# A change to a kernel

A Trainium2 kernel in raw Bass. Each change is traced through the code before it is run; then its result is given, and at the end why.

## The inputs

From the reference program:

~~~python
D_MODEL = 1024
BATCH = 1
SEQ = 256
DEPTH = 2
ATTN_HEADS = 8
ATTN_HEAD_DIM = 64
ATTN_WIDTH = ATTN_HEADS * ATTN_HEAD_DIM
IDX_HEADS = 4
IDX_HEAD_DIM = 64
MAX_TOPK = 256
Q_BLOCK = 128
HGRN_HEADS = 4
HGRN_KEY_DIM = 128
HGRN_VAL_DIM = 128
HGRN_F_WIDTH = HGRN_HEADS * HGRN_KEY_DIM
HGRN_WIDTH = HGRN_HEADS * HGRN_VAL_DIM
HGRN_CHUNK = 64
D_FF = -(-8 * D_MODEL // (3 * 256)) * 256
ROPE_THETA = 10000.0
EPS = 1e-6
IN_WIDTHS = (ATTN_WIDTH, ATTN_WIDTH, ATTN_WIDTH,
             IDX_HEADS * IDX_HEAD_DIM, IDX_HEAD_DIM, IDX_HEADS,
             HGRN_F_WIDTH, HGRN_F_WIDTH, HGRN_WIDTH, HGRN_WIDTH,
             D_MODEL, D_MODEL)
D_IN = sum(IN_WIDTHS)
DEPTH_2 = 1
D_MIX = D_MODEL
ATTN_WIDTH_2 = D_MIX // 2
HEAD_DIM = 64
N_HEADS = ATTN_WIDTH_2 // HEAD_DIM
CONV_WIDTH = D_MIX - ATTN_WIDTH_2
CONV_GROUPS = CONV_WIDTH // HEAD_DIM
CONV_K = 31
D_IN_2 = 3 * ATTN_WIDTH_2 + N_HEADS + 2 * CONV_WIDTH
D_FF_2 = int(math.ceil((8 * D_MODEL / 3) / 256) * 256)
def setup_inputs(seed=0):
    out = dict(first_inputs(seed))
    for name, value in second_inputs(seed + 1).items():
        if name != "x":
            out[name + "_2"] = value
    return out
def setup_inputs(seed=0):
    import zlib
    import numpy as np
    out = dict(_drawn_inputs(seed))
    spreads = {}
    factors = {'norm_mix': 4.07,
     'norm_ffn': 4.4,
     'q_norm': 8.0,
     'k_norm': 8.0,
     'hgrn_norm': 8.0,
     'hgrn_lower_bound': 6.234,
     'conv_b_2': 64.0,
     'conv_ln_g_2': 37.312,
     'conv_ln_b_2': 200.0,
     'mix_pre_g_2': 13.019,
     'mix_post_g_2': 34.224,
     'ffn_pre_g_2': 27.312,
     'ffn_post_g_2': 36.6,
     'ada_b_2': 4.0}
    for name, (base, spread) in spreads.items():
        noise = np.random.default_rng([zlib.crc32(name.encode()), seed]).standard_normal(out[name].shape)
        drawn = base * np.exp(spread * noise) if base else spread * noise
        out[name] = __import__('jax').numpy.asarray(drawn.astype(out[name].dtype))
    for name, factor in factors.items():
        out[name] = (out[name] * factor).astype(out[name].dtype)
    return out
~~~

## The kernel

This version passes the check below. Parts that the changes do not touch are left out, as marked.

~~~python
import math
from contextlib import ExitStack
import numpy as np
import concourse.bass as bass
from concourse import mybir
F32 = mybir.dt.float32
F32R = mybir.dt.float32r
I32 = mybir.dt.int32
U8 = mybir.dt.uint8
ALU = mybir.AluOpType
ACT = mybir.ActivationFunctionType
AX = mybir.AxisListType.X
P = 128
D = 1024
T = 256
NT = T // P
KC = D // P
DH = 64
H = 8
IH = 4
TOPK = 64
RH = 4
# ... lines 23 to 25 left out
CONV_K = 31
SCALE = DH ** -0.5
# ... lines 28 to 34 left out
UC = 256
# ... lines 36 to 77 left out
UNITS = plan_units()
U0 = {b: min(n for n, u in enumerate(UNITS) if u[1] == b) for b in range(3)}
UOUT = {b: min(n for n, u in enumerate(UNITS) if u[0] in ("out", "tout") and u[1] == b) for b in range(3)}
# ... lines 81 to 96 left out
NTH_NORM = {1: 0, 3: 1, 4: 2, 5: 3}
# ... lines 98 to 109 left out
    count, bank, last, out, free_at = {"act": 0, "dve": 0, "gu": 0}, 0, {}, [], []
# ... lines 111 to 134 left out
BANKS, MOD_FREE = plan_banks()
def build(nc, a, out):
    base = (nc.sbuf_base + 31) // 32 * 32
    def at(name, shape, dt, off_kb):
        return nc.alloc_sbuf_tensor_at(name, shape, dt, offset=base + int(off_kb * 1024))[:]
# ... lines 140 to 142 left out
    xT = at("xT", [P, KC, T], F32, 96)
    hh = at("h_hi", [P, KC, T], F32R, 104)
    hl = at("h_lo", [P, KC, T], F32R, 112)
    hn = at("h_norm", [P, KC, T], F32, 120)
    rel = at("rel", [P, IH, T], F32, 120)
    ytm = at("y_tm", [P, NT, 512], F32, 120)
    scr = at("scratch", [P, RH, T], F32, 124)
# ... lines 150 to 183 left out
    prT = at("probsT", [P, H, NT, P], F32, 167)
# ... lines 185 to 187 left out
    ya_h = at("ya_hi", [P, 4, T], F32R, 175)
    ya_l = at("ya_lo", [P, 4, T], F32R, 179)
# ... lines 190 to 208 left out
    cv = at("conv_acc", [P, 4, T], F32, 188)
    diag = [at(f"conv_diagonal{j}", [P, P], F32, (194, 155, 148, 124)[j // 8] + 0.5 * (j % 8)) for j in range(CONV_K)]
    yc_h = at("conv_out_hi", [P, 4, T], F32R, 148)
    yc_l = at("conv_out_lo", [P, 4, T], F32R, 155)
    sgate = at("conv_gate", [P, 2, T], F32, 192)
    lfa = at("f_abs", [8, T], F32, 152)
# ... lines 215 to 221 stand in the diff
    gain_diag = at("gain_diagonal", [P, KC, P], F32, 160)
    top = [base + 199 * 1024]
    def small(name, shape, dt=F32):
        t = nc.alloc_sbuf_tensor_at(name, shape, dt, offset=top[0])[:]
# ... lines 226 to 231 left out
    ones = small("ones", [P, P])
# ... lines 233 to 243 left out
    den = small("row_sum", [P, NT, H])
    cact = small("c_act", [P, KC])
    mod = small("mod", [P, 6, KC])
    gain = small("gain2", [P, 4, KC])
# ... lines 248 to 252 left out
    ident = con[:, 0:P]
# ... lines 254 to 259 left out
    S = [nc.alloc_psum_tensor(f"stream{i}", [P, 512], F32)[:] for i in range(4)]
    A = [nc.alloc_psum_tensor(f"steps{i}", [P, 512], F32)[:] for i in range(4)]
    sem = nc.alloc_semaphore
    class Event:
        def __init__(self, name, n=1):
            self.sem, self.n, self.seen = sem(name), n, 0
        def at(self, b, i=0):
            return self.sem, b * self.n + i + 1
        def upto(self, b):
            return self.sem, (b + 1) * self.n
# ... lines 270 to 272 left out
        def step(self):
            self.count += 1
            self.last = (self.sem, self.count)
            return self.sem, 1
        def mark(self, event):
            event.seen += 1
            self.last = (event.sem, event.seen)
            return event.sem, 1
    landed = [sem(f"raw_landed{i}") for i in range(RAW)]
    ada_landed = [sem(f"ada_landed{i}") for i in range(2)]
    split_hi, split_lo, unit_done = sem("split_hi"), sem("split_lo"), sem("unit_done")
# ... lines 284 to 286 left out
    evac = {"act": sem("evac_by_act"), "dve": sem("evac_by_dve")}
# ... lines 288 to 291 left out
    n_sq, n_ms, n_rs, n_hn, n_hi, n_lo = (Event(n, k) for n, k in (
# ... lines 293 to 301 left out
    x_turned, x_set, o_sq2, o_rs2 = Event("x_turned", 4), Event("x_tm_set", 4), Event("out_squares", 4), Event("out_rstd", 2)
# ... lines 303 to 306 left out
    evac["mod"] = ada_read.sem
# ... lines 308 to 314 left out
    a_lg, a_mx, a_ex, a_pt, a_pte, a_pv, a_y, a_yt, a_hi, a_lo = (Event(n, k) for n, k in (
        ("logits", 8), ("row_max_set", 2), ("probs_set", 2), ("probs_transposed", 6), ("probsT_set", 6),
        ("attended", 2), ("y_scaled", 2), ("y_transposed", 2), ("ya_hi_set", 2), ("ya_lo_set", 2)))
    r_k, r_m, r_lv, r_o, r_sq, r_var, r_rs, r_y, r_hi, r_lo, r_free, r_copy = (
        Event(n, k) for n, k in (
# ... lines 320 to 322 left out
    k_long, k_pack = Event("keys_decayed", 6), Event("keys_packed", 7)
    flip_set = Event("reversed_ident_set")
    r_back, r_back_set = Event("values_turned_back"), Event("values_reversed")
    r_diag, m_half = Event("diagonals_taken", 2), Event("merge_half", 2)
# ... lines 327 to 339 stand in the diff
        return UNITS[m][2]
    def unit(b, name):
        return next(m for m, u in enumerate(UNITS) if u[1] == b and u[2] == name and u[0] in ("tm", "tw", "fm"))
    def ncols(m):
# ... lines 344 to 346 left out
    def bank(m, i=0):
        return S[BANKS[m][0][i]]
    def evacuated(m):
        return evac[evac_engine(UNITS[m])], BANKS[m][2]
# ... lines 351 to 356 stand in the diff
        c = (h // 2) % 2
        return B[h % 2 + 2 * (h // 4)][:, T * c:T * c + T]
    def level_bank(i):
        return A[LEVEL_BANK[i]].rearrange("p (c q) -> p c q", c=RH)
# ... lines 361 to 367 left out
    def load_ada(sp, i):
        b, j = i // ADA_LAYER, i % ADA_LAYER
        if j == 0:
            sp.wait_ge(unit_done, UOUT[b])
# ... lines 372 to 376 left out
    def load(sp, m):
# ... lines 378 to 381 left out
        if kind == "merge":
            half = slot.rearrange("p (k n) -> p k n", n=UC)
            sp.dma_start(half[:, 0:4, :], block_cols(a["w_proj_attn"], b, c, w)).then_inc(done, 16)
            sp.dma_start(half[:, 4:8, :], block_cols(a["w_proj_hgrn"], b, c, w)).then_inc(done, 16)
# ... lines 386 to 419 left out
    def _(pe):
# ... lines 421 to 455 left out
        def stream(count, before=None, between=None):
            for _ in range(count):
# ... lines 458 to 467 left out
                for e, c in BANKS[m][1]:
                    pe.wait_ge(evac[e], c)
# ... lines 470 to 488 left out
                elif kind == "tw":
                    k0 = 0 if first_half(UNITS[m]) else 4
                    for t, k in in_order(NT, 4):
# ... lines 492 to 495 left out
                        pe.matmul(dst, h_l[:, k0 + k, ts], hi[:, k, :], start=False, stop=False)
                        mm = pe.matmul(dst, h_h[:, k0 + k, ts], lo[:, k, :], start=False, stop=k0 + k == KC - 1)
                elif kind == "merge":
                    for half in range(2):
                        mm = merge_half(m, half)
                elif kind == "down" and b == 2:
                    pe.wait_ge(*f_lo.at(b, name))
# ... lines 503 to 509 stand in the diff
                    g_h, g_l = gu_h[name % 2], gu_l[name % 2]
                    pe.wait_ge(*f_lo.at(b, name))
                    for n in range(KC):
                        for k in range(2):
                            ws = (slice(None), k, slice(P * n, P * n + P))
                            mm = three(A[n // 2][:, T * (n % 2):T * (n % 2) + T], hi[ws], lo[ws], g_h[:, k, :],
# ... lines 516 to 531 left out
        def half_unit(n):
            m = cur[0]
            if n == 0:
                pe.wait_ge(*lo_at(m))
                for e, c in BANKS[m][1]:
                    pe.wait_ge(evac[e], c)
# ... lines 538 to 545 left out
        def modulation(b, g):
            if g == 0:
                pe.wait_ge(*ones_rounded.at(b))
                pe.wait_ge(evac[MOD_FREE[b][0]], MOD_FREE[b][1])
# ... lines 550 to 567 left out
        def normed(ni, pairs=range(4)):
            return {2 * j: [n_lo.at(NTH_NORM[ni], j)] for j in pairs}
# ... lines 570 to 578 left out
        def attend(b, qt, free):
            n_s = P * (qt + 1)
            qs = slice(P * qt, P * qt + P)
            B = A
            for x in free:
                pe.wait_ge(*x)
            for n, h in enumerate(HEAD_ORDER):
                if (b, qt, n) == (2, 1, 4):
                    yield
                    pe.wait_ge(*a_lo.at(2, 0))
# ... lines 589 to 596 left out
            yield
            pe.wait_ge(*a_ex.at(b, qt))
            n_t = 0
            for h in range(H):
                for s in range(qt + 1):
                    mm = pe.transpose(B[n_t // 4][:, P * (n_t % 4):P * (n_t % 4) + P], pr[:, h, P * s:P * s + P], ident)
                    n_t += 1
# ... lines 604 to 609 stand in the diff
                    pe.wait_ge(*a_pte.at(b, (0, 2)[qt] + h // (4 // (qt + 1))))
                for s in range(qt + 1):
                    mm = pe.matmul(pv[:, DH * h:DH * h + DH], prT[:, h, s, :], v[:, s, DH * h:DH * h + DH],
                                   start=s == 0, stop=s == qt)
            mm.then_inc(a_pv.sem, 1)
            yield
# ... lines 616 to 621 left out
        def last_chunk():
            for e, c in BANKS[UOUT[2] + 3][1]:
                pe.wait_ge(evac[e], c)
# ... lines 625 to 632 left out
            yield
        def gain_rows(i):
            pe.wait_ge(*g_diag.at(i))
            if i == 0:
                pe.wait_ge(*x_set.at(0, 2))
            for c in range(KC):
                mm = pe.matmul(row_bank[i][c // 4][:, P * (c % 4):P * (c % 4) + P], ones, gain_diag[:, c, :], start=True, stop=True)
# ... lines 640 to 652 stand in the diff
            pe.wait_ge(*x_norm.at(0, half))
            pe.wait_ge(*x_scaled.at(0, half))
            for k in range(4 * half, 4 * half + 4):
                for t in range(NT):
                    mm = pe.transpose(A[k // 2][:, T * (k % 2) + P * t:T * (k % 2) + P * t + P],
                                      xn[:, 2 * t + half, P * (k % 4):P * (k % 4) + P], ident)
                if k % 2:
                    mm.then_inc(h_turned.sem, 1)
        def high_parts_first():
# ... lines 662 to 664 left out
            for e, c in BANKS[m][1]:
                pe.wait_ge(evac[e], c)
            hi = wh[m % SPL].rearrange("p (k n) -> p k n", k=KC)
            lo = wl[m % SPL].rearrange("p (k n) -> p k n", k=KC)
            for j in range(4):
                pairs = [(n, k) for n in range(2) for k in (2 * j, 2 * j + 1)]
                pe.wait_ge(*n_hi.at(NTH_NORM[5], j))
# ... lines 672 to 675 left out
                pe.wait_ge(*n_lo.at(NTH_NORM[5], j))
# ... lines 677 to 680 left out
        def feed_forward(b):
            if b == 2:
# ... lines 683 to 686 left out
                pe.wait_ge(*g_set.upto(1))
# ... lines 688 to 692 left out
            pe.wait_ge(*n_rs.at(2 * b + 1))
# ... lines 694 to 719 left out
        def mixer(b):
# ... lines 721 to 767 left out
            second = attend(b, 1, [a_lo.at(b, 0)])
# ... lines 769 to 778 left out
            pe.wait_ge(*a_lo.at(b, 1))
# ... lines 780 to 783 left out
            for i in range(8):
# ... lines 785 to 788 left out
                if i == 2 or i == 6:
                    pe.wait_ge(*(r_diag.upto(b) if i == 2 else r_free.at(b, 2)))
# ... lines 791 to 803 left out
                if i == 1:
                    pe.wait_ge(*r_diag.upto(b))
                    pe.wait_ge(*evacuated(unit(b, "hi1")))
                    pe.wait_ge(*flip_set.at(b))
                    pe.matmul(A[0][:, :], flip, v[:, 1, :], start=True, stop=True).then_inc(r_back.sem, 1)
            stream(1)
            pe.wait_ge(*r_free.upto(b))
            pe.wait_ge(*r_copy.upto(b))
# ... lines 812 to 825 left out
            stream(1, {2 * j: [g_lo.at(b, j)] for j in range(4)})
            stream(3)
            feed_forward(b)
        pe.wait_ge(*ones_set.at(0))
        mixer(0)
        mixer(1)
        pe.wait_ge(*sh_lo.at(0))
# ... lines 833 to 840 stand in the diff
        next(first)
        stream(1)
        next(first)
        stream(1)
        next(second)
        pe.wait_ge(*evacuated(unit(2, "v1")))
        next(first)
        next(taps)
        next(first)
        next(taps)
        next(second)
# ... lines 852 to 869 stand in the diff
        gain_rows(0)
        stream(2)
        gain_rows(1)
        feed_forward(2)
    @block.scalar
    def _(act):
        lane = Lane("act_lane")
# ... lines 877 to 881 left out
        def f(out_, in_, func, **kw):
            return act.activation(out_, in_, func, **kw)
        def split(m):
# ... lines 885 to 890 left out
            f(wh[m % SPL][:, 0:n], raw[m % RAW][:, 0:n], ACT.Copy).then_inc(split_hi, 1)
        def step():
            cur[0] += 1
        def split_ahead():
            split(cur[0] - 1 + SPL)
# ... lines 896 to 908 left out
        def rstd(dst, src, n, ev_in, ev_out, load=True):
# ... lines 910 to 912 left out
            f(dst, src, ACT.Ln, scale=1.0 / n, bias=eps[0:dst.shape[0], :]).then_inc(*lane.step())
            act.wait_ge(*lane.last)
            f(dst, dst, ACT.Exp, scale=-0.5).then_inc(*lane.mark(ev_out))
        def shift_hi(i):
            f(xs_h[:, :, T:T + 2], mod[:, 3 * i, :].unsqueeze(2).broadcast_to([P, KC, 2]), ACT.Copy).then_inc(*lane.mark(sh_hi))
# ... lines 918 to 927 left out
        def square(ni, j):
            f(hn[:, 2 * j:2 * j + 2, :], xT[:, 2 * j:2 * j + 2, :], ACT.Square).then_inc(*lane.mark(n_sq))
        def normed_hi(ni):
            for j in range(4):
                act.wait_ge(*n_hn.at(NTH_NORM[ni], j))
                if ni < 4:
                    f(hh[:, 2 * j:2 * j + 2, :], hn[:, 2 * j:2 * j + 2, :], ACT.Copy).then_inc(*lane.mark(n_hi))
                else:
                    for k in (2 * j, 2 * j + 1):
                        ins = f(hh[:, k, :], hn[:, k, :], ACT.Identity, bias=mod[:, 3 * (ni - 4), k:k + 1])
                        ins.then_inc(*(lane.mark(n_hi) if k % 2 else lane.step()))
        def diagonal_gains(i):
            for c in range(KC):
                ins = f(gain_diag[:, c, :], ident, ACT.Copy, scale=gain[:, 2 + i, c:c + 1])
                ins.then_inc(*(lane.mark(g_diag) if c == KC - 1 else lane.step()))
        def rows_in(i):
            for n in range(2):
                act.wait_ge(*g_row.at(i, n))
# ... lines 946 to 952 stand in the diff
            act.wait_ge(*lane.last)
            f(dst[:, t:t + 1], sums[:, 2 * t + 1:2 * t + 2], ACT.Ln, scale=1.0 / D, bias=rest[:, t:t + 1]).then_inc(*lane.step())
            act.wait_ge(*lane.last)
# ... lines 956 to 968 stand in the diff
            out_squares(1, p_part.at(0, 1))
            out_factor(0)
            out_squares(2, p_part.at(0, 2))
            x_squares(0)
            out_squares(3, (unit_done, UOUT[2] + 4))
# ... lines 974 to 977 left out
            f(rs_x, rest_x, ACT.Ln, scale=1.0 / D, bias=eps).then_inc(*lane.step())
            act.wait_ge(*lane.last)
            f(rs_x, rs_x, ACT.Exp, scale=-0.5).then_inc(*lane.mark(x_rs))
            act.wait_ge(*lane.last)
            for j in (2, 3):
                f(xn[:, j, :], x_tm[:, j, :], ACT.Copy, scale=rs_x[:, 1:2]).then_inc(*lane.mark(x_scaled))
            for j in range(4):
# ... lines 985 to 996 stand in the diff
            for j in range(4):
                out_squares(j, d_part.at(2, j) if j < 3 else (unit_done, len(UNITS)))
                if j % 2:
                    out_factor(j // 2)
        def attend(b, qt):
            n_s = P * (qt + 1)
            B = A
            act.wait_ge(*a_mx.at(b, qt))
            for h in range(H):
                scale = qsc[:, H * qt + h:H * qt + h + 1] if b < 2 else SCALE
                ins = f(pr[:, h, 0:n_s], pr[:, h, 0:n_s], ACT.Exp, scale=scale, bias=mx[:, qt, h:h + 1],
                        accum_out=den[:, qt, h:h + 1])
# ... lines 1009 to 1012 left out
            yield
            n_b = 2 * (qt + 1)
            for i in range(n_b):
                act.wait_ge(*a_pt.at(b, (0, 2)[qt] + i))
                if qt == 0:
                    dst = prT[:, 4 * i:4 * i + 4, 0, :]
                else:
# ... lines 1020 to 1025 stand in the diff
            yield
        def feed_forward(b):
            if b < 2:
                f(ones_r, ones, ACT.Copy).then_inc(*lane.mark(ones_rounded))
            for i in range(FS):
# ... lines 1031 to 1047 left out
                f(gu_h[i % 2].rearrange("p c t -> p (c t)"), gu, ACT.Copy).then_inc(f_hi.sem, 1)
                lane.last = f_hi.at(b, i)
                if b < 2 and i - 1 in ADA_STEPS:
                    for j in ADA_GROUPS[ADA_STEPS.index(i - 1)]:
# ... lines 1052 to 1055 left out
                        f(ada_h[:, j % 4, :], ada_sum[:, j % 4, :], ACT.Copy).then_inc(ada_hi, 1)
# ... lines 1057 to 1064 left out
        def mixer(b, x_ready):
# ... lines 1066 to 1115 left out
            for qt in range(NT):
# ... lines 1117 to 1120 left out
                for i in range(2):
                    src = (A[2 + i] if qt == 0 else A[i]).rearrange("p (c t) -> p c t", c=2)
                    ins = f(rel.rearrange("p (c i) t -> p i c t", i=2)[:, i, :, 0:n_s], src[:, :, 0:n_s], ACT.Relu,
                            scale=DH ** -0.5)
# ... lines 1125 to 1149 left out
            first, second = attend(b, 0), attend(b, 1)
# ... lines 1151 to 1192 left out
            for i in range(8):
# ... lines 1194 to 1217 left out
                else:
                    f(AT[:, :, 2, :], level_bank(i), ACT.Copy).then_inc(*lane.mark(r_copy))
# ... lines 1220 to 1222 left out
            for i in range(2):
                act.wait_ge(*r_o.at(b, i))
                f(scr[:, 2 * i:2 * i + 2, :].rearrange("p c t -> p (c t)"), A[2 + i], ACT.Square).then_inc(*lane.mark(r_sq))
            act.preload_act_table_set("natural_log_exp_and_others")
            halves = [rso[:, 2 * i:2 * i + 2, :].rearrange("p c t -> p (c t)") for i in range(2)]
            for i in range(2):
                act.wait_ge(*r_var.at(b, i))
                f(halves[i], A[i], ACT.Ln, scale=1.0 / P, bias=eps).then_inc(*lane.step())
            act.wait_ge(*lane.last)
            for i in range(2):
                f(halves[i], halves[i], ACT.Exp, scale=-0.5).then_inc(*lane.mark(r_rs))
            tick()
            unit_in()
            f(gb[:, 6:8, :], b2(here()), ACT.Copy).then_inc(*emptied())
            act.wait_ge(*r_y.at(b))
            f(yh_h, scr, ACT.Copy).then_inc(*lane.mark(r_hi))
# ... lines 1239 to 1241 left out
            for j in range(4):
                tick()
                act.wait_ge(*g_mix.at(b, j))
                f(hh[:, 2 * j:2 * j + 2, :].rearrange("p c t -> p (c t)"), mixa[j % 2], ACT.Copy).then_inc(*lane.mark(g_hi))
            for j in range(4):
                step()
                act.wait_ge(*evacuated(UOUT[b] + j))
# ... lines 1249 to 1267 left out
        rstd(rs, A[0][:, 0:T], D, n_ms.at(4), n_rs)
        def diagonals(n):
            for j in range(8 * n, min(8 * n + 8, CONV_K)):
                o = COLS["conv_w"][0] + CONV_K * 3 + j
                ins = f(diag[j], ident, ACT.Copy, scale=par[:, o:o + 1])
                ins.then_inc(*(lane.mark(c_diag) if j in (7, 15, 23, CONV_K - 1) else lane.step()))
        tick()
        normed_hi(4)
        shifted_in(sgate, here(), ACT.Sigmoid, v_sig)
        tick(2)
        act.preload_act_table_set("natural_log_exp_and_others")
        unit_in()
        z = bank(here())[0:8, 0:T]
        bf = pc("b_f")[0:8, :]
        f(lfa, z, ACT.Abs, bias=bf).then_inc(*lane.step())
        act.wait_ge(*lane.last)
        f(lfa, lfa, ACT.Exp, scale=-1.0).then_inc(*lane.step())
        act.wait_ge(*lane.last)
        f(lfa, lfa, ACT.Ln, bias=1.0).then_inc(*lane.mark(c_f))
# ... lines 1287 to 1292 left out
        f(qa[DH:DH + H], ident[DH:DH + H, DH:DH + H].unsqueeze(2).broadcast_to([H, H, T]), ACT.Copy).then_inc(*lane.step())
        act.wait_ge(*c_cum.at(0))
        f(ka[DH:DH + H], lfa.unsqueeze(1).broadcast_to([H, H, T]), ACT.Copy, scale=-1.0 / SCALE).then_inc(*lane.mark(c_rows))
        act.wait_ge(*n_lo.upto(NTH_NORM[4]))
        for i, dst in enumerate((qa, ka)):
            for j in range(2):
                step()
                unit_in()
                for n in range(2):
                    ins = f(dst[0:DH, 4 * j + n:4 * j + 4:2, :], b2(here())[DH * n:DH * n + DH], ACT.Copy)
                    ins.then_inc(*(emptied() if n else lane.step()))
# ... lines 1304 to 1309 stand in the diff
            step()
            unit_in()
            f(v[:, :, UC * j:UC * j + UC], b2(here()), ACT.Copy).then_inc(*emptied())
            if j == 0:
                next(first)
                diagonals(3)
            split_ahead()
        next(first)
        next(second)
# ... lines 1319 to 1334 stand in the diff
            act.wait_ge(*lane.last)
            f(yc_h[:, c, :], cv[:, c, :], ACT.Copy).then_inc(*lane.mark(c_hi))
        diagonal_gains(0)
        tick()
# ... lines 1339 to 1348 left out
    def _(dve):
        lane = Lane("dve_lane")
        cur = [0]
        tt, ts_, stt = dve.tensor_tensor, dve.tensor_scalar, dve.scalar_tensor_tensor
# ... lines 1353 to 1362 left out
        def step():
            cur[0] += 1
        def split_ahead(behind=(0,)):
            for n in behind:
                split(cur[0] - 1 + SPL - n)
# ... lines 1368 to 1378 left out
        def fold(j, squares, done):
            dve.wait_ge(*squares)
            tt(hn[:, 2 * j, :], hn[:, 2 * j, :], hn[:, 2 * j + 1, :], ALU.add).then_inc(*lane.mark(done))
        def shift_lo(i):
            dve.wait_ge(*sh_hi.at(i))
            tt(xs_l[:, :, T:T + 2], mod[:, 3 * i, :].unsqueeze(2).broadcast_to([P, KC, 2]),
               xs_h[:, :, T:T + 2].bitcast(F32), ALU.subtract).then_inc(*lane.mark(sh_lo))
# ... lines 1386 to 1462 left out
        def qk(b, i, x):
# ... lines 1464 to 1469 left out
            tt(x, x, rot, ALU.add).then_inc(*lane.step())
            dve.wait_ge(*qk_rs.at(b, 0))
            ts_(qsc, qsc, SCALE, None, ALU.mult).then_inc(*lane.step())
# ... lines 1473 to 1475 left out
            tt(x3, x3, qss[:, i, :].unsqueeze(2).broadcast_to([P, NT * H, DH]), ALU.mult).then_inc(*lane.mark(qk_rot))
        def select(b, qt):
# ... lines 1478 to 1481 left out
            for h in range(IH):
                w = iwh[:, qt, h:h + 1]
                if h == 0:
                    ts_(sc, rel[:, h, 0:n_s], w, None, ALU.mult).then_inc(*lane.step())
# ... lines 1486 to 1490 left out
            stt(sc, seen, -NEG, sc, ALU.add, ALU.add).then_inc(*lane.step())
# ... lines 1492 to 1501 left out
            ts_(sel[:, qt, 0:n_s], sc, TAKEN, None, ALU.is_equal).then_inc(*lane.step())
            dve.wait_ge(*lane.last)
            stt(sel[:, qt, 0:n_s], sel[:, qt, 0:n_s], -NEG, seen, ALU.mult, ALU.add).then_inc(*lane.mark(s_sel))
            yield
        def attend(b, qt, bias):
            n_s = P * (qt + 1)
            B = A
            if qt:
                dve.wait_ge(*a_pt.at(b, 1))
            for n, h in enumerate(HEAD_ORDER):
# ... lines 1512 to 1515 left out
                dve.tensor_tensor_reduce(pr[:, h, 0:n_s], logit_bank(B, h)[:, 0:n_s], bias,
                                            1.0, TAKEN, ALU.add, ALU.max, mx[:, qt, h:h + 1]).then_inc(*lane.step())
# ... lines 1518 to 1520 left out
            else:
                ts_(mx[:, qt, :], mx[:, qt, :], -SCALE, None, ALU.mult).then_inc(*lane.mark(a_mx))
            yield
# ... lines 1524 to 1530 stand in the diff
            yield
            dve.wait_ge(*a_hi.at(b, qt))
            src = (B[3] if qt == 0 else B[1]).rearrange("p (c q) -> p c q", c=4)
            qs = slice(P * qt, P * qt + P)
            tt(ya_l[:, :, qs], src, ya_h[:, :, qs].bitcast(F32), ALU.subtract).then_inc(*lane.mark(a_lo))
            yield
# ... lines 1537 to 1539 left out
        def longer_blocks(i):
            first, second = halves(blk[i], 1)
            tt(blk[i + 1].unsqueeze(3), first, second, ALU.mult).then_inc(*lane.step())
        def longer_decay(b, i):
# ... lines 1544 to 1551 left out
            tt(k1, k1, ahead.unsqueeze(3).broadcast_to([P, RH, n, h]), ALU.mult).then_inc(*lane.step())
            if i < 6:
                tt(k2, k2, behind.unsqueeze(3).broadcast_to([P, RH, n, h]), ALU.mult).then_inc(*lane.mark(k_long))
            dve.wait_ge(*r_lv.at(b, 2 + i))
            tt(q2, q2, first.broadcast_to([P, RH, T // (2 * h), h]), ALU.mult).then_inc(*lane.mark(r_m))
        def take(b, i):
            h = 2 ** i
            dve.wait_ge(*(r_free.at(b, i - 1) if i else r_diag.upto(b)))
# ... lines 1560 to 1563 left out
        def sum_ada(i):
# ... lines 1565 to 1567 left out
            ts_(acc, w[:, 0, :], cact[:, 0:1], None, ALU.mult).then_inc(*lane.step())
# ... lines 1569 to 1572 left out
        def feed_forward(b):
            if b < 2:
                dve.wait_ge(*cact_set.at(0))
            for i in range(FS):
# ... lines 1577 to 1579 left out
                if late:
                    if i == 0:
                        dve.wait_ge(*n_rs.at(2 * b + 1))
# ... lines 1583 to 1615 left out
        def mixer(b):
# ... lines 1617 to 1658 left out
            first, second = attend(b, 0, sel[:, 0, 0:P]), attend(b, 1, sel[:, 1, :])
# ... lines 1660 to 1786 left out
        def setup_lb():
# ... lines 1788 to 1806 left out
            ts_(oml, lbs, -1.0, 1.0, ALU.mult, ALU.add).then_inc(*lane.mark(lb_set))
        def setup_rope():
# ... lines 1809 to 1819 left out
            for t in range(NT):
                ts_(ang[:, t, :], inv, posf[:, t:t + 1], None, ALU.mult).then_inc(*lane.step())
            for i, (dst, turn, add) in enumerate(((sinT[:, :, 32:64], 0.0, 0.0), (cosT[:, :, 0:32], 0.25, math.pi / 2))):
                k, r = rope_w[:, 1 + 2 * i], rope_w[:, 2 + 2 * i]
                dve.wait_ge(*lane.last)
                ts_(k, ang, 1 / two_pi, turn, ALU.mult, ALU.add).then_inc(*lane.step())
                dve.wait_ge(*lane.last)
                ts_(k, k, magic, magic, ALU.add, ALU.subtract).then_inc(*lane.step())
                src = ang
                for p_ in parts:
                    dve.wait_ge(*lane.last)
                    stt(r, k, -p_, src, ALU.mult, ALU.add).then_inc(*lane.step())
                    src = r
                dve.wait_ge(*lane.last)
                ts_(r, r, add, math.pi * (1 - 1e-7), ALU.add, ALU.min).then_inc(*lane.step())
# ... lines 1835 to 1837 left out
        def setup_tables():
            dve.wait_ge(*rope_trig.at(0))
            dve.tensor_copy(cosT[:, :, 32:64], cosT[:, :, 0:32]).then_inc(*lane.step())
            ts_(sinT[:, :, 0:32], sinT[:, :, 32:64], -1.0, None, ALU.mult).then_inc(*lane.step())
            dve.wait_ge(*lane.last)
        dve.memset(ones, 1.0).then_inc(*lane.mark(ones_set))
# ... lines 1844 to 1848 left out
        dve.wait_ge(*n_rs.at(4))
# ... lines 1850 to 1852 left out
        dve.memset(upad[:, :, 0:CONV_K - 1], 0.0).then_inc(*lane.step())
        ts_(vis, vis, -NEG, None, ALU.add).then_inc(*lane.step())
        def conv(taps, chunks):
            for j in taps:
                for c in chunks:
                    o = COLS["conv_w"][0] + CONV_K * c + j
                    w, src = par[:, o:o + 1], upad[:, c, j:j + T]
                    if j == 0:
                        ts_(cv[:, c, :], src, w, pc("conv_b", c), ALU.mult, ALU.add).then_inc(*lane.step())
# ... lines 1862 to 1868 stand in the diff
        dve.wait_ge(*v_sig.at(0))
        for c in range(2):
            ins = stt(upad[:, c, CONV_K - 1:PADW], cv[:, 2 + c, :], sbias[:, 1, c:c + 1], sgate[:, c, :], ALU.add, ALU.mult)
            ins.then_inc(*(lane.mark(v_set) if c else lane.step()))
        dve.wait_ge(*lane.last)
        conv(range(0, 1), (0, 1))
        split_ahead()
# ... lines 1876 to 1879 left out
        dve.wait_ge(*c_f.at(0))
        ts_(lfm, bank(m)[0:8, 0:T], pc("b_f")[0:8, :], 0.0, ALU.add, ALU.min).then_inc(*emptied())
        dve.wait_ge(*lane.last)
        tt(lfm, lfm, lfa, ALU.subtract).then_inc(*lane.step())
        dve.wait_ge(*lane.last)
        for t in range(NT):
            s = slice(P * t, P * t + P)
            dve.tensor_tensor_scan(lfa[:, s], ones[0:8, :], lfm[:, s], lfa[:, P * t - 1:P * t] if t else 0.0,
                                      ALU.mult, ALU.add).then_inc(*(lane.mark(c_cum) if t else lane.step()))
# ... lines 1889 to 1903 left out
        first, second = (attend(2, qt, vis[:, T - P * (qt + 1):T]) for qt in range(NT))
# ... lines 1905 to 1907 left out
        next(second)
        next(first)
        conv(range(18, 22), (2,))
        next(first)
        conv(range(22, 26), (2,))
        next(second)
# ... lines 1914 to 1928 stand in the diff
        for c in range(4):
            dve.wait_ge(*c_hi.at(0, c))
            tt(yc_l[:, c, :], cv[:, c, :], yc_h[:, c, :].bitcast(F32), ALU.subtract).then_inc(*lane.mark(c_lo))
        def gained_out(i, j):
            dve.wait_ge(*g_set.at(i, j % 2))
            dve.wait_ge(*o_sq2.at(i, j))
            tt(yg[:, j, :], A[j], gain_row[i][:, j % 2, :], ALU.mult).then_inc(*lane.step())
# ... lines 1936 to 1943 left out
        dve.wait_ge(*x_set.upto(0))
# ... lines 1945 to 1951 left out
        tt(rest_x, sum_x[:, 0:4:2], sum_x[:, 1:4:2], ALU.add).then_inc(*lane.mark(x_ms2))
        dve.wait_ge(*x_rs.at(0))
        for j in range(2):
            ts_(xn[:, j, :], x_tm[:, j, :], rs_x[:, 0:1], None, ALU.mult).then_inc(*lane.mark(x_norm))
# ... lines 1956 to 1967 stand in the diff
        low(0)
        low(1)
        affine(3)
        low(2)
        low(3)
        split_ahead()
# ... lines 1974 to 2030 left out
~~~

## The check

Each version is built for the chip and then run in the instruction-level simulator with its race detector on. The run must end, and the outputs must be finite and agree with the reference within bounds. A version can fail by a data race, a semaphore race, a deadlock, NaN or inf, wrong values, a read of memory that it has not written, or a refusal by the build. The simulator fills memory that was never written with NaN and refuses most reads of bytes that still belong to an earlier tile.

## Change 1, to the kernel above

~~~diff
--- before.py
+++ after.py
@@ -215,7 +215,8 @@
     lfm = at("f_min", [8, T], F32, 153)
     y2 = at("y2", [P, KC, T], F32, 128)
     ytmp = at("y2_term", [P, 2, T], F32, 136)
-    x_tm = at("x_tm", [P, 4, 512], F32, 128)
+    x_tm = xT.rearrange("p (j c) t -> p j (c t)", j=4)
+    hn2 = at("h_norm_third", [P, KC, T], F32, 128)
     yg = at("y_gained", [P, 4, 512], F32, 136)
     gain_row = [at("mixer_gain_row", [P, 2, 512], F32, 144), at("ffn_gain_row", [P, 2, 512], F32, 152)]
     xn = at("x_tm_normed", [P, 4, 512], F32, 167)
@@ -327,13 +328,15 @@
     g_sig, g_scaled = Event("gates_set", 2), Event("gates_scaled", 3)
     f_act, q_act, hg_act = Event("forget_set", 2), Event("hgrn_q_set", 2), Event("hgrn_gate_set", 2)
     g_mix, g_hi, g_lo = Event("mixed", 4), Event("mixed_hi", 4), Event("mixed_lo", 4)
+    y_pv, y_y, y_yt, y_hi, y_lo = (Event("second_" + n, 2) for n in ("attended", "y_scaled", "y_transposed", "ya_hi_set", "ya_lo_set"))
     f_gu, f_hi, f_lo = Event("gu_set", FS), Event("gu_hi_set", FS), Event("gu_lo_set", FS)
     evac["gu"] = f_gu.sem
     c_diag, c_tap, c_pe = Event("diagonals_set", 4), Event("last_chunk_summed"), Event("last_chunk_set")
+    c_fold2 = Event("conv_squares_folded")
     c_rows, v_set = Event("cum_rows_set"), Event("values_set")
-    c_f, c_cum, c_conv, c_ms, c_mu, c_cen, c_sq, c_var, c_rs, c_aff, c_act, c_hi, c_lo = (
+    c_f, c_cum, c_fold, c_ms, c_mu, c_cen, c_sq, c_var, c_rs, c_aff, c_act, c_hi, c_lo = (
         Event(n, k) for n, k in (
-            ("f_parts", 1), ("cum_set", 1), ("conv_set", 1), ("conv_sum", 1), ("conv_mean", 1),
+            ("f_parts", 1), ("cum_set", 1), ("conv_folded", 1), ("conv_sum", 1), ("conv_mean", 1),
             ("conv_centred", 1), ("conv_squares", 1), ("conv_var", 1), ("conv_rstd", 1), ("conv_affine", 4),
             ("conv_silu", 4), ("conv_hi_set", 4), ("conv_lo_set", 4)))
     def name_of(m):
@@ -351,6 +354,7 @@
     HEAD_ORDER = (0, 2, 1, 3, 4, 6, 5, 7)
     conv_bank = bank(UOUT[2] + 3)
     turn_bank = [bank(UOUT[2] + j) for j in range(3)]
+    y_bank = [A[1], turn_bank[0]]
     row_bank = [turn_bank[1:3], [turn_bank[2], conv_bank]]
     sum_x, rest_x, rs_x = den[:, 0, 4:8], den[:, 1, 2:4], mx[:, 0, 0:2]
     def logit_bank(B, h):
@@ -503,7 +507,9 @@
                     mm = turned(hi, lo, gu_h[name % 2], gu_l[name % 2], 0, name == 0, d_part if name == FS - 1 else None)
                 elif kind == "tout":
                     y_h, y_l, k0 = (ya_h, ya_l, 2 * name) if name < 2 else (yc_h, yc_l, 2 * name - 4)
-                    pe.wait_ge(*(a_lo.upto(2) if name < 2 else c_lo.at(0, k0 + 1)))
+                    if name == 0:
+                        pe.wait_ge(*a_lo.at(2, 0))
+                    pe.wait_ge(*(y_lo.at(0, name) if name < 2 else c_lo.at(0, k0 + 1)))
                     mm = turned(hi, lo, y_h, y_l, k0, name == 0, p_part if name == 3 else None)
                 elif kind == "down":
                     ready(0)
@@ -604,6 +610,27 @@
                     if n_t % 4 == 0:
                         mm.then_inc(a_pt.sem, 1)
             yield
+            if (b, qt) == (2, 1):
+                for half in range(2):
+                    for h in range(4 * half, 4 * half + 4):
+                        if h % 2 == 0:
+                            pe.wait_ge(*a_pte.at(b, 2 + h // 2))
+                        for s in range(2):
+                            mm = pe.matmul(B[2 * half][:, DH * (h - 4 * half):DH * (h - 4 * half) + DH], prT[:, h, s, :],
+                                           v[:, s, DH * h:DH * h + DH], start=s == 0, stop=s == 1)
+                    mm.then_inc(y_pv.sem, 1)
+                for half in range(2):
+                    yield
+                    if half:
+                        for e, n in BANKS[UOUT[2]][1]:
+                            pe.wait_ge(evac[e], n)
+                    pe.wait_ge(*y_y.at(0, half))
+                    for c in range(2):
+                        mm = pe.transpose(y_bank[half][:, P * c:P * c + P],
+                                          ytm[:, 1, 256 * half + P * c:256 * half + P * c + P], ident)
+                    mm.then_inc(y_yt.sem, 1)
+                yield
+                return
             pv = B[2] if qt == 0 else B[0]
             for h in range(H):
                 if h % (4 // (qt + 1)) == 0:
@@ -640,13 +667,8 @@
                 if c % 4 == 3:
                     mm.then_inc(g_row.sem, 1)
         def turn_x(j):
-            if j < 3:
-                for e, c in BANKS[UOUT[2] + j][1]:
-                    pe.wait_ge(evac[e], c)
-            else:
-                pe.wait_ge(*x_set.at(0, 0))
             for c in range(4):
-                mm = pe.transpose(turn_bank[j % 3][:, P * c:P * c + P], xT[:, 4 * (j % 2) + c, P * (j // 2):P * (j // 2) + P],
+                mm = pe.transpose(A[j][:, P * c:P * c + P], xT[:, 4 * (j % 2) + c, P * (j // 2):P * (j // 2) + P],
                                   ident)
             mm.then_inc(x_turned.sem, 1)
         def turn_h(half):
@@ -833,8 +855,15 @@
         stream(1, gained(4))
         norm_sum(4)
         stream(1)
-        stream(7, normed(4))
+        pe.wait_ge(*n_rs.at(4))
+        turn_x(0)
+        turn_x(1)
+        stream(1, normed(4))
+        turn_x(2)
+        turn_x(3)
+        stream(6)
         pe.wait_ge(*c_rows.at(0))
+        pe.wait_ge(*x_set.upto(0))
         first = attend(2, 0, [evacuated(unit(2, "k1"))])
         second = attend(2, 1, [a_pte.at(2, 1)])
         taps = last_chunk()
@@ -852,18 +881,13 @@
         next(taps)
         next(taps)
         next(second)
-        for j in range(3):
-            turn_x(j)
-        pe.wait_ge(*c_pe.at(0))
-        pe.wait_ge(*c_conv.at(0))
-        for k in range(4):
-            mm = pe.matmul(conv_bank[:, T:2 * T], ones, cv[:, k, :], start=k == 0, stop=k == 3)
+        pe.wait_ge(*c_fold.at(0))
+        mm = pe.matmul(conv_bank[:, T:2 * T], ones, hn2[:, 0, :], start=True, stop=True)
         mm.then_inc(c_ms.sem, 1)
         next(second)
-        turn_x(3)
-        pe.wait_ge(*c_sq.at(0))
-        for k in range(4):
-            mm = pe.matmul(conv_bank[:, 0:T], ones, scr[:, k, :], start=k == 0, stop=k == 3)
+        next(second)
+        pe.wait_ge(*c_fold2.at(0))
+        mm = pe.matmul(conv_bank[:, 0:T], ones, scr[:, 0, :], start=True, stop=True)
         mm.then_inc(c_var.sem, 1)
         next(second)
         stream(2)
@@ -946,7 +970,7 @@
                 f(gain_row[i][:, n, :], row_bank[i][n], ACT.Copy).then_inc(*lane.mark(g_set))
         def x_turned_in(j):
             act.wait_ge(*x_turned.at(0, j))
-            f(x_tm[:, j, :], turn_bank[j % 3], ACT.Copy).then_inc(*lane.mark(x_set))
+            f(x_tm[:, j, :], A[j], ACT.Copy).then_inc(*lane.mark(x_set))
         def row_factor(dst, sums, rest, t, event):
             act.wait_ge(*lane.last)
             f(rest[:, t:t + 1], sums[:, 2 * t:2 * t + 1], ACT.Identity, scale=1.0 / D, bias=eps).then_inc(*lane.step())
@@ -956,13 +980,13 @@
             f(dst[:, t:t + 1], dst[:, t:t + 1], ACT.Exp, scale=-0.5).then_inc(*lane.mark(event))
         def out_squares(j, ready):
             act.wait_ge(*ready)
-            f(hn[:, 2 * j:2 * j + 2, :].rearrange("p c t -> p (c t)"), A[j], ACT.Square, accum_out=den[:, 0, j:j + 1])\
+            f(hn2[:, 2 * j:2 * j + 2, :].rearrange("p c t -> p (c t)"), A[j], ACT.Square, accum_out=den[:, 0, j:j + 1])\
                 .then_inc(*lane.mark(o_sq2))
         def out_factor(t):
             row_factor(rs_t, den[:, 0, 0:4], den[:, 1, 0:2], t, o_rs2)
         def x_squares(j):
             act.wait_ge(*x2_new.at(0, j))
-            f(hn[:, 2 * j:2 * j + 2, :].rearrange("p c t -> p (c t)"), x_tm[:, j, :], ACT.Square, accum_out=sum_x[:, j:j + 1])\
+            f(hn2[:, 2 * j:2 * j + 2, :].rearrange("p c t -> p (c t)"), x_tm[:, j, :], ACT.Square, accum_out=sum_x[:, j:j + 1])\
                 .then_inc(*(lane.mark(x_sq2) if j == 3 else lane.step()))
         def mixer_out():
             out_squares(0, p_part.at(0, 0))
@@ -985,12 +1009,12 @@
                 if j == 2:
                     act.wait_ge(*h_turned.at(0, 2))
                     for k in (4, 5):
-                        f(hn[:, k, :], A[2][:, T * (k % 2):T * (k % 2) + T], ACT.Identity, scale=gain[:, 1, k:k + 1],
+                        f(hn2[:, k, :], A[2][:, T * (k % 2):T * (k % 2) + T], ACT.Identity, scale=gain[:, 1, k:k + 1],
                           bias=mod[:, 3, k:k + 1]).then_inc(*lane.step())
                     act.wait_ge(*lane.last)
                 else:
                     act.wait_ge(*n_hn.at(NTH_NORM[5], j if j < 2 else 2))
-                f(hh[:, 2 * j:2 * j + 2, :], hn[:, 2 * j:2 * j + 2, :], ACT.Copy).then_inc(*lane.mark(n_hi))
+                f(hh[:, 2 * j:2 * j + 2, :], hn2[:, 2 * j:2 * j + 2, :], ACT.Copy).then_inc(*lane.mark(n_hi))
             rows_in(1)
         def final_out():
             act.preload_act_table_set("natural_log_exp_and_others")
@@ -1020,6 +1044,13 @@
                     dst = prT[:, 2 * i:2 * i + 2, :, :].rearrange("p h s q -> p (h s) q")
                 f(dst, B[i].rearrange("p (n q) -> p n q", n=4), ACT.Copy).then_inc(*lane.mark(a_pte))
             yield
+            if (b, qt) == (2, 1):
+                for half in range(2):
+                    act.wait_ge(*y_yt.at(0, half))
+                    f(ya_h[:, 2 * half:2 * half + 2, P:2 * P], y_bank[half][:, 0:256].rearrange("p (c q) -> p c q", c=2), ACT.Copy)\
+                        .then_inc(*lane.mark(y_hi))
+                yield
+                return
             act.wait_ge(*a_yt.at(b, qt))
             src = (B[3] if qt == 0 else B[1]).rearrange("p (c q) -> p c q", c=4)
             f(ya_h[:, :, P * qt:P * qt + P], src, ACT.Copy).then_inc(*lane.mark(a_hi))
@@ -1304,6 +1335,11 @@
                 split_ahead()
                 if not (i and j):
                     diagonals(2 * i + j)
+                if i == 0:
+                    if j == 0:
+                        act.wait_ge(*x_turned.upto(0))
+                    x_turned_in(2 * j)
+                    x_turned_in(2 * j + 1)
         first, second = attend(2, 0), attend(2, 1)
         next(first)
         for j in range(2):
@@ -1319,16 +1355,13 @@
         act.wait_ge(*c_tap.at(0))
         f(cv[:, 3, :], conv_bank[:, 0:T], ACT.Identity, bias=pc("conv_b", 3)).then_inc(*lane.mark(c_pe))
         next(second)
-        for j in range(3):
-            x_turned_in(j)
         act.wait_ge(*gains_set.at(1))
         act.wait_ge(*c_ms.at(0))
         f(rs, conv_bank[:, T:2 * T], ACT.Copy, scale=1.0 / 512).then_inc(*lane.mark(c_mu))
         act.wait_ge(*c_cen.at(0))
         f(scr, cv, ACT.Square).then_inc(*lane.mark(c_sq))
-        x_turned_in(3)
+        next(second)
         rstd(rs, conv_bank[:, 0:T], 512, c_var.at(0), c_rs)
-        next(second)
         for c in range(4):
             act.wait_ge(*c_aff.at(0, c))
             f(cv[:, c, :], cv[:, c, :], ACT.Silu, bias=pc("ln_b", c)).then_inc(*lane.mark(c_act))
@@ -1524,7 +1557,22 @@
             dve.wait_ge(*a_ex.at(b, qt))
             dve.reciprocal(den[:, qt, :], den[:, qt, :]).then_inc(*lane.step())
             dve.wait_ge(*lane.last)
-            dve.wait_ge(*a_pv.at(b, qt))
+            if (b, qt) != (2, 1):
+                dve.wait_ge(*a_pv.at(b, qt))
+            if (b, qt) == (2, 1):
+                for half in range(2):
+                    dve.wait_ge(*y_pv.at(0, half))
+                    hs = slice(4 * half, 4 * half + 4)
+                    tt(ytm[:, 1, 256 * half:256 * half + 256].rearrange("p (h d) -> p h d", h=4),
+                       B[2 * half][:, 0:256].rearrange("p (h d) -> p h d", h=4),
+                       den[:, 1, hs].unsqueeze(2).broadcast_to([P, 4, DH]), ALU.mult).then_inc(*lane.mark(y_y))
+                    yield
+                for half in range(2):
+                    dve.wait_ge(*y_hi.at(0, half))
+                    tt(ya_l[:, 2 * half:2 * half + 2, P:2 * P], y_bank[half][:, 0:256].rearrange("p (c q) -> p c q", c=2),
+                       ya_h[:, 2 * half:2 * half + 2, P:2 * P].bitcast(F32), ALU.subtract).then_inc(*lane.mark(y_lo))
+                yield
+                return
             pv = B[2] if qt == 0 else B[0]
             tt(ytm[:, qt, :].rearrange("p (h d) -> p h d", h=H), pv.rearrange("p (h d) -> p h d", h=H),
                       den[:, qt, :].unsqueeze(2).broadcast_to([P, H, DH]), ALU.mult).then_inc(*lane.mark(a_y))
@@ -1862,7 +1910,7 @@
                     else:
                         dve.wait_ge(lane.sem, lane.count + 1 - len(chunks))
                         ins = stt(cv[:, c, :], src, w, cv[:, c, :], ALU.mult, ALU.add)
-                        ins.then_inc(*(lane.mark(c_conv) if j == CONV_K - 1 and c == 2 else lane.step()))
+                        ins.then_inc(*lane.step())
         step()
         shifted_evac(cv[:, 2:4, :], 1, True)
         dve.wait_ge(*lane.last)
@@ -1914,15 +1962,26 @@
         conv(range(26, CONV_K), (2,))
         step()
         split_ahead()
+        dve.wait_ge(*lane.last)
+        tt(hn2[:, 0, :], cv[:, 0, :], cv[:, 1, :], ALU.add).then_inc(*lane.step())
+        dve.wait_ge(*lane.last)
+        tt(hn2[:, 0, :], hn2[:, 0, :], cv[:, 2, :], ALU.add).then_inc(*lane.step())
+        dve.wait_ge(*lane.last)
+        dve.wait_ge(*c_pe.at(0))
+        tt(hn2[:, 0, :], hn2[:, 0, :], cv[:, 3, :], ALU.add).then_inc(*lane.mark(c_fold))
         step()
         split_ahead()
         step()
         dve.wait_ge(*c_mu.at(0))
-        dve.wait_ge(*c_pe.at(0))
         tt(cv, cv, rs.unsqueeze(1).broadcast_to([P, 4, T]), ALU.subtract).then_inc(*lane.mark(c_cen))
-        split_ahead()
+        next(second)
+        dve.wait_ge(*c_sq.at(0))
+        tt(scr[:, 0:2, :], scr[:, 0:2, :], scr[:, 2:4, :], ALU.add).then_inc(*lane.step())
+        dve.wait_ge(*lane.last)
+        tt(scr[:, 0, :], scr[:, 0, :], scr[:, 1, :], ALU.add).then_inc(*lane.mark(c_fold2))
         next(second)
         next(second)
+        split_ahead()
         dve.wait_ge(*c_rs.at(0))
         for c in range(4):
             stt(cv[:, c, :], cv[:, c, :], pc("ln_g", c), rs, ALU.mult, ALU.mult).then_inc(*lane.mark(c_aff))
@@ -1956,12 +2015,12 @@
         def affine(j):
             dve.wait_ge(*h_turned.at(0, j))
             for k in (2 * j, 2 * j + 1):
-                ins = ts_(hn[:, k, :], A[j][:, T * (k % 2):T * (k % 2) + T], gain[:, 1, k:k + 1], mod[:, 3, k:k + 1],
+                ins = ts_(hn2[:, k, :], A[j][:, T * (k % 2):T * (k % 2) + T], gain[:, 1, k:k + 1], mod[:, 3, k:k + 1],
                           ALU.mult, ALU.add)
                 ins.then_inc(*(lane.mark(n_hn) if k % 2 else lane.step()))
         def low(j):
             dve.wait_ge(*n_hi.at(NTH_NORM[5], j))
-            tt(hl[:, 2 * j:2 * j + 2, :], hn[:, 2 * j:2 * j + 2, :], hh[:, 2 * j:2 * j + 2, :].bitcast(F32), ALU.subtract)\
+            tt(hl[:, 2 * j:2 * j + 2, :], hn2[:, 2 * j:2 * j + 2, :], hh[:, 2 * j:2 * j + 2, :].bitcast(F32), ALU.subtract)\
                 .then_inc(*lane.mark(n_lo))
         affine(0)
         affine(1)
~~~

### Trace

1. Hunks in order.
- SBUF: `x_tm` becomes a view of `xT` (96–104 KB); `hn2` takes 128–136 KB, the old `x_tm` bytes.
- Events: five `y_*` events of 2, `c_fold2`; `c_conv` becomes `c_fold`.
- `y_bank = [A[1], turn_bank[0]]`.
- tout: name 0 waits `a_lo.at(2, 0)`, names 0 and 1 wait `y_lo`.
- PE attend (2,1): values in halves to A[0], A[2]; transposes to A[1], turn_bank[0].
- `turn_x`: targets A[j], waits removed, called around the first `normed(4)` unit; `x_set.upto(0)` waited before attention.
- PE tail: one matmul each for `c_ms`, `c_var`.
- ACT: `x_turned_in` reads A[j] in the q units; squares, norm 5 use `hn2`; new y branch; `next(second)` moves before `rstd`.
- DVE: y halves, plain `lane.step()` in conv, folds, moved `split_ahead`; `affine`, `low` use `hn2`.

2. Does writing `x_tm` destroy `xT` too early? `x_turned_in(0)` overwrites xT[:, 0:2], which turn_x(0) and turn_x(2) both read. ACT first does `act.wait_ge(*x_turned.upto(0))`, value 4, so all sixteen transposes are complete. DVE also reads xT to form norm 4's `hn`. `normed_hi(4)` waited `n_hn` for j = 0..3 before the q units, so those reads are over. The squares of xT were ACT's own and precede n_rs. Later users name `x_tm`, with the same shape [P, 4, 512].

3. Are A[0..3] free for turn_x? PE waits `n_rs.at(4)`. That is marked by the Exp, which waited on the Ln that read A[0][:, 0:T]. The norm's squares needed the finished xT, hence the evacuated down sums in A[1..3]. ACT reads A[j] four times. Before logits touch A, PE waits `x_set.upto(0)` = 4. Could it cycle? turn_x(3) precedes `stream(6)`, and ACT needs only x_turned there; the copies fall in q0 and q1, before k1. No cycle.

4. PE's generator `second` yields at n == 4, after logits, after transposes, then twice in the half loop and once at the end: six. Calls: one after v1's stream, one after the taps, one after two more taps, then one after `c_ms`, one right behind it, one after `c_var`. That is six, so the last transpose is issued before `stream(2)`.

5. Halves by number. a_pte has n = 6, so half 0, h = 0 waits 2*6+2+1 = 15 (A[0] evacuated), h = 2 waits 16. Half 1, h = 4 waits 17 (A[2] evacuated), h = 6 waits 18 (A[3]). A[0] cols 0:256 and A[2] cols 0:256 are thus free when written. prT heads 2i, 2i+1 come from bank i, which matches. DVE reads A[0] after y_pv 1 while PE writes A[2]; separate banks. Transposes for half 0 go to A[1], whose evacuation (16) was waited. For half 1 they go to turn_bank[0] after the BANKS waits; PE also passed `evacuated(unit(2, "v1"))`.

6. Deadlock across the three queues:
- DVE finishes max, conv, waits `c_pe`, marks `c_fold`, then waits `c_mu`.
- ACT does exp, c_pe, the four prT copies, then waits `c_ms`. PE supplies it from `c_fold`. ACT marks c_mu.
- DVE marks c_cen, then takes half 0: y_pv 1 comes from PE call 4, which needs prT copies already issued. y_y 1.
- ACT marks c_sq, waits y_yt 1, given by PE call 5 after y_y 1.
- DVE folds, marks c_fold2; PE sums c_var, then call 6 waits y_y 2.
- DVE's next call gives y_y 2 without needing y_hi. PE gives y_yt 2, ACT y_hi 2, DVE y_lo 2. Only then does ACT wait c_var, already posted.
The chain ends with no circular wait. DVE's three calls match its three new yields; ACT's one matches.

7. Does the later DVE `split_ahead` starve somebody? It still stands before the `c_rs` wait. Between its old and new place PE runs no stream unit that needs that split, and ACT's waits are y_yt and c_var, neither of which needs it either. The inner waits of split are left out; nothing printed ties them to the moved section.

8. conv_bank: `c_ms` writes cols T:2T after ACT read 0:T. PE dropped `c_pe`, yet `c_fold` is marked behind DVE's `dve.wait_ge(*c_pe.at(0))`. `c_var` writes 0:T after c_fold2, behind c_sq, behind c_cen, behind c_mu, so ACT's read of T:2T is finished. No bank meeting of two engines.

9. Fold data. `dve.wait_ge(*lane.last)` follows the conv tap 30 of chunk 2. Chunks 0 and 1 used the same lane earlier. Each in-place add waits for the one before; chunk 3 waits c_pe. Sum of four chunks times `ones` equals the old four matmuls. The squares: scr[0]+scr[2], scr[1]+scr[3], then their sum. Equal up to rounding. Both operands are fp32 SBUF and on the same partitions, legal for VectorE.

10. `hn2[:, 0, :]` is written at 128–129 KB before the second exp, earlier than the old x_tm writes. Could a live tensor lie there? Query or key operands would be safe, since DVE has passed the last logits. `pr` would not be. Its address is in left-out lines, as are those of `qa`, `ka` and `v`, so no printed line shows an overlap. Later, `out_squares(0)` overwrites hn2 only after p_part, behind PE's read.

11. tout. Name 0 waits a_lo 5 (query tile 0, all chunks) and y_lo 1 (chunks 0, 1); name 1 waits y_lo 2 (chunks 2, 3). turned writes A[0..3]: DVE's reads of A[0] and A[2] ended with y_y 2, waited by PE; A[1] was read by y_hi 1 and y_lo 1; A[3] by a_pte 18. Removed increments a_pv, a_y, a_lo for (2,1) have no printed waiter left.

12. gain_rows(0) writes turn_bank[1], turn_bank[2], whose BANKS waits left with turn_x. Are they covered? PE waited for v1's evacuation by ACT, after which q, k, v copies are complete, and stream(2) adds the waits of the first two tout units. The BANKS table itself is left out. turn_bank[0]'s readers are both ahead of y_lo 2.

13. ytm[:, 1] at 122–124 KB does not meet scr (124–128) or hn2. The second y_y reads den[:, 1, 4:8]; rest_x and out factors write den only after p_part. In norm 5, `affine`, ACT's pair 4 and 5, n_hi and `low` all name hn2 consistently; final_out's squares follow d_part, past n_lo. Six semaphores are added; the total cannot be formed from the printed lines.

14. Weighing: no fault is shown by printed lines. The riskiest new accesses are ACT overwriting xT through `x_tm`, closed by `x_turned.upto(0)` with the `n_hn` waits, and the early write of hn2[:, 0], whose neighbours are unseen. If anything fails, that early write would give a race or wrong values. The forecast is a pass.

Verdict before the run: it passes the check (chance of passing: 84 in 100).

### Result

The version passed the check. It also gave the right result on a Trainium2 chip.

## Why change 1 passed

A near version failed with a data race:

~~~text
RaceCondition: Single-core race (core 0)
WRITE(scratch_67) without proper synchronization with prior op READ(conv_diagonal24_163) which is PE instruction #6719, but this WRITE is only synchronized with PE instructions through #6710.
Prior Instruction I-7874 :  PE Matmult wait:S[diagonals_set]>=4 out=[dt.float32@stream2_set:[[512, 128], [1, 256]]] in=[dt.float32@conv_in_137_set+882:[[1144, 128], [1, 256]], dt.float32@conv_diagonal24_163_set:[[128, 128], [1, 128]]] start_tensor_calc=False stop_tensor_calc=False tile_size=(128, 128) tile_position=(0, 0) 
[cut]
~~~

From that version to this one (the hunks that bear on the fault; 10 others are left out):

~~~diff
--- before.py
+++ after.py
@@ -880,5 +883,5 @@
         next(second)
         pe.wait_ge(*c_fold.at(0))
-        mm = pe.matmul(conv_bank[:, T:2 * T], ones, scr[:, 0, :], start=True, stop=True)
+        mm = pe.matmul(conv_bank[:, T:2 * T], ones, hn2[:, 0, :], start=True, stop=True)
         mm.then_inc(c_ms.sem, 1)
         next(second)
@@ -1961,10 +1964,10 @@
         split_ahead()
         dve.wait_ge(*lane.last)
-        tt(scr[:, 0, :], cv[:, 0, :], cv[:, 1, :], ALU.add).then_inc(*lane.step())
+        tt(hn2[:, 0, :], cv[:, 0, :], cv[:, 1, :], ALU.add).then_inc(*lane.step())
         dve.wait_ge(*lane.last)
-        tt(scr[:, 0, :], scr[:, 0, :], cv[:, 2, :], ALU.add).then_inc(*lane.step())
+        tt(hn2[:, 0, :], hn2[:, 0, :], cv[:, 2, :], ALU.add).then_inc(*lane.step())
         dve.wait_ge(*lane.last)
         dve.wait_ge(*c_pe.at(0))
-        tt(scr[:, 0, :], scr[:, 0, :], cv[:, 3, :], ALU.add).then_inc(*lane.mark(c_fold))
+        tt(hn2[:, 0, :], hn2[:, 0, :], cv[:, 3, :], ALU.add).then_inc(*lane.mark(c_fold))
         step()
         split_ahead()
~~~

The delicate place is the first convolution fold. `diag` puts taps 24 to 30 at 124 KB plus 0.5 KB each, and `scr` starts at 124 KB, so `scr[:, 0, :]` (124 to 125 KB) covers diagonals 24 and 25. PE reads them for chunk 3 until the sum behind `c_tap`. The first two fold adds stand before `dve.wait_ge(*c_pe.at(0))`, so nothing holds them behind those reads.

The near version wrote these adds to `scr[:, 0, :]`. Its message names the write of `scratch_67` and the PE read of `conv_diagonal24_163`. The input offset 882 is 3*286 + 24, which is chunk 3, tap 24; PE was synchronized only through #6710. The message does not print the writer; likely it is the first DVE add.

This version writes `hn2[:, 0, :]`, 128 to 129 KB, outside all printed diagonals. `scr` is first written in this stretch by `f(scr, cv, ACT.Square)`, behind `c_cen`, `c_mu`, `c_ms`, `c_fold` and `c_pe`, and ACT marks `c_pe` only after `c_tap`. The later fold in `scr` waits `c_sq`. The rule comes from code and message: names sharing bytes need a completion wait between one engine's read and another engine's overwrite.

The trace in hindsight. The forecast was right, but the trace closed the real risk only in part. Step 10 picked out the early write of `hn2[:, 0, :]`, which is the deciding place, yet never set the `diag` addresses beside it. Steps 9 and 13 handle `scr` without noting that diagonals 24 to 30 share its bytes. The chain that protects the `scr` squares is in step 8, used there only for `conv_bank`. Step 10 says too firmly that `hn2[:, 0, :]` is written before the second exp: the first two adds are not ordered against that exp, and the last add waits `c_pe`, which ACT marks after it. Recounted: the `a_pte` waits 15 to 18, six PE calls of `second`, `a_lo` 5, six added semaphores. Step 7 rested on the left-out body of `split`, step 10 on left-out addresses, step 12 on the left-out `BANKS` table; the pass settles these for the simulator, and the chip run gave the right result.

To carry over. When a change puts a new intermediate into a reused SBUF range, list every name over those bytes, arrays built in a comprehension included. Check that a wait on the last reader's completion stands before the first write, not only before the last one.
